# A change to a kernel

A Trainium2 kernel in raw Bass. Each change is traced through the code before it is run; then its result is given, and at the end why.

## The inputs

From the reference program:

~~~python
D_MODEL = 1024
BATCH = 1
SEQ = 256
DEPTH = 1
RET_HEADS = 8
RET_HEAD_DIM = 64
RET_WIDTH = RET_HEADS * RET_HEAD_DIM
RET_CHUNK = 128
MLA_HEADS = 8
MLA_NOPE_DIM = 64
MLA_ROPE_DIM = 32
MLA_V_DIM = 64
MLA_Q_RANK = 256
MLA_KV_RANK = 128
MLA_WIDTH = MLA_HEADS * MLA_V_DIM
MIX_WIDTH = RET_WIDTH + MLA_WIDTH
IN_WIDTH = 4 * RET_WIDTH + MLA_Q_RANK + MLA_KV_RANK + MLA_ROPE_DIM
D_FF = 2816
CONV_WIDTH = 3
Q_BLOCK = 128
ROPE_BASE = 10000.0
EPS = 1e-6
ATTN_GROUPS = ((128, 1), (512, 4), (2048, 16))
ATTN_HEADS_PER_GROUP = 8
ATTN_HEAD_DIM = 64
ATTN_BLOCK = 128
N_ATTN_HEADS = len(ATTN_GROUPS) * ATTN_HEADS_PER_GROUP
ATTN_QKV_WIDTH = 3 * N_ATTN_HEADS * ATTN_HEAD_DIM
ATTN_OUT = ATTN_HEADS_PER_GROUP * ATTN_HEAD_DIM
GLA_HEADS = 4
GLA_DK = D_MODEL // 2
GLA_DV = D_MODEL
GLA_HK = GLA_DK // GLA_HEADS
GLA_HV = GLA_DV // GLA_HEADS
GLA_GATE_RANK = 16
GLA_TAU = 16.0
GLA_CHUNK = 64
D_FF_2 = 4 * D_MODEL
N_BRANCHES = 2
D_IN = sum(_IN_SIZES)
def setup_inputs(seed=0):
    out = dict(first_inputs(seed))
    for name, value in second_inputs(seed + 1).items():
        if name != "x":
            out[name + "_2"] = value
    return out
def setup_inputs(seed=0):
    import zlib
    import numpy as np
    out = dict(_drawn_inputs(seed))
    spreads = {}
    factors = {'ret_gn_w': 5.306,
     'mla_q_norm_w': 8.0,
     'mla_kv_norm_w': 8.0,
     'ffn_norm_w': 3.346,
     'conv_b': 6.606,
     'norm1_g_2': 3.893,
     'attn_q_norm_g_2': 8.0,
     'attn_k_norm_g_2': 8.0,
     'gla_gate_bias_2': 4.11,
     'gla_out_norm_g_2': 8.0,
     'branch_gate_bias_2': 4.026,
     'norm2_g_2': 3.252}
    for name, (base, spread) in spreads.items():
        noise = np.random.default_rng([zlib.crc32(name.encode()), seed]).standard_normal(out[name].shape)
        drawn = base * np.exp(spread * noise) if base else spread * noise
        out[name] = __import__('jax').numpy.asarray(drawn.astype(out[name].dtype))
    for name, factor in factors.items():
        out[name] = (out[name] * factor).astype(out[name].dtype)
    return out
~~~

## The kernel

This version passes the check below. Parts that the changes do not touch are left out, as marked.

~~~python
from collections import namedtuple
from contextlib import ExitStack
import numpy as np
import concourse.bass as bass
from concourse import mybir
P = 128
F32 = mybir.dt.float32
F32R = mybir.dt.float32r
I32 = mybir.dt.int32
ALU = mybir.AluOpType
ACT = mybir.ActivationFunctionType
AX = mybir.AxisListType
TOKENS, D = 256, 1024
TT = TOKENS // P
# ... lines 15 to 18 left out
RH, RD = 8, 64
RW = RH * RD
MH, NOPE, PE_D, MV = 8, 64, 32, 64
# ... lines 22 to 41 left out
for _name, _n in (("attn_norm_w", 8), ("ffn_norm_w", 8), ("norm1_g_2", 8), ("norm2_g_2", 8),
                  ("branch_gate_bias_2", 16), ("ret_gn_w", 4), ("ones", 4), ("mla_q_norm_w", 2), ("mla_kv_norm_w", 1),
# ... lines 44 to 50 left out
C_IDENT = 0
C_INVF = C_IDENT + P
C_CAUSAL = C_INVF + 48
C_DECAY = C_CAUSAL + 3 * P
C_DIL = C_DECAY + RH * 3 * P
C_LEVEL = C_DIL + 9 * P
C_END = C_LEVEL + (LEVELS + 1) * P
def constants():
    t = np.zeros((P, C_END), np.float32)
    t[:, C_IDENT:C_IDENT + P] = np.eye(P)
    t[:, C_INVF:C_INVF + 32] = 10000.0 ** (-np.arange(0, 64, 2) / 64)
    t[:, C_INVF + 32:C_INVF + 48] = 10000.0 ** (-np.arange(0, 32, 2) / 32)
# ... lines 63 to 66 left out
    for h in range(RH):
        log_gamma = np.log1p(-(2.0 ** (-5.0 - h)))
        for n, shift in enumerate((0, P, 0)):
            d = shift + i[None, :] - i[:, None]
            at = C_DECAY + (3 * h + n) * P
            t[:, at:at + P] = np.where(d >= 0, np.exp(log_gamma * np.maximum(d, 0)), 0) * RD ** -0.5
# ... lines 73 to 96 left out
PARTS = ("x", "x_turned", "positions", "w_in", "w_uq", "w_ukv", "w_out", "w_up", "w_down", "final_norm_w", "w_in_2",
# ... lines 98 to 136 left out
SEMAPHORES = (
    "x_in first_x0 first_x1 first_x2 first_x3 first_w0 first_w1 first_w2 act_warm ident_in pos_in consts_in vecs_in fw_in gate_up_in levels_in dil_in out_stored "
    "hi_done lo_done mm_done acc_free0 acc_free1 "
    "act_chain dve_chain pool_chain "
    "ssq inverse_rms x_scaled x_turned h_hi_done h_lo_done x_added x_tiles tile_done "
# ... lines 142 to 148 stand in the diff
    "gla_e gla_qe gla_level gla_taken gla_o gla_go gla_ssq gla_ready gate_free gate_done "
    "go_turned go_hi go_lo "
    "att_squared att_ms root_guessed root_found att_scaled att_turned att_T "
    "att_scores att_masked att_exp att_normed att_turnedp att_pt att_pv oa_hi oa_lo "
    "mix_taken mix_ready mix_hi mix_lo "
# ... lines 154 to 156 left out
def two_blocks_kernel(nc, w, consts, out):
    with ExitStack() as ctx:
        def sb(name, shape, dt=F32):
            return ctx.enter_context(nc.sbuf_tensor(name, shape, dt))
        bank = ctx.enter_context(nc.psum_tensor("bank", [P, 8, 512], F32))
# ... lines 162 to 165 left out
        a_hi = sb("a_hi", [P, 12, TOKENS], F32R)
        a_lo = sb("a_lo", [P, 12, TOKENS], F32R)
# ... lines 168 to 172 left out
        st = sb("stats", [P, 96])
# ... lines 174 to 176 left out
        acc_free = (s.acc_free0, s.acc_free1)
# ... lines 178 to 183 left out
        def area(at, *dims):
            n = 1
            for d in dims:
                n *= d
            v = arena[:, at:at + n]
            if len(dims) == 2:
                return v.rearrange("p (a b) -> p a b", b=dims[1])
            if len(dims) == 3:
                return v.rearrange("p (a b c) -> p a b c", b=dims[1], c=dims[2])
            if len(dims) == 4:
                return v.rearrange("p (a b c d) -> p a b c d", b=dims[1], c=dims[2], d=dims[3])
            return v
        def column(name, k=0):
            r = VEC[name][0] + k
            return vec[:, r:r + 1]
# ... lines 199 to 205 left out
        def pair(c, width=512):
            return bank[:, 2 * (c % 2):2 * (c % 2) + 2, 0:width]
        xn = area(0, TT, D)
        proj = area(4096, TT, 2464)
        causal = area(9024, 3 * P)
        decay = area(9408, RH, 3 * P)
        q_pe = area(12480, TT, MH, PE_D)
        ret_w = area(12992, RH, 3 * P)
        ret_out = area(12992, TT, RW)
        sT = area(16064, 2, 2, 3 * P)
        mqT = area(17600, MH // 2, TOKENS)
        mkT = area(18624, MH // 2, TOKENS)
        qpT = area(19648, 2, TOKENS)
        kpT = area(20160, TOKENS)
        v_tok = area(20416, TT, MH * MV)
        k_pe = area(21440, TT, P)
        rqT = area(21696, RH // 2, TOKENS)
        rkT = area(22720, RH // 2, TOKENS)
# ... lines 224 to 226 left out
        rope_tmp = area(0, 2, RH * RD // 2)
# ... lines 228 to 230 left out
        angle = area(25280, 2, TT, 48)
        turns = area(25472, 2, TT, 48)
        pos_i = area(25664, TT)
        pos_f = area(25666, TT)
        invf = area(25668, 48)
# ... lines 236 to 276 left out
        def _(sp):
            def load_slab(slot, m, dst, src):
                if not isinstance(m, int) or m >= RAW:
                    sp.wait_ge(s.lo_done, m * 2 - 2 * RAW + 2)
                sp.dma_start(dst, src).then_inc(raw_in[slot], 16)
# ... lines 282 to 288 left out
                load_slab(m0 % RAW, m, raw[:, m0 % RAW, :].rearrange("p (k c) -> p k c", k=k), src)
            for q in range(4):
                at = 0 if q == 0 else KT + 2 * q * TOKENS
                end = KT + 2 * (q + 1) * TOKENS
                sp.dma_start(arena[:, 17600 + at:17600 + end], w.x_turned[:, at:end]).then_inc(first_x[q], 16)
# ... lines 294 to 304 stand in the diff
            sp.dma_start(causal, consts[:, C_CAUSAL:C_CAUSAL + 3 * P]).then_inc(s.consts_in, 16)
            sp.dma_start(decay, consts[:, C_DECAY:C_DIL].rearrange("p (h c) -> p h c", h=RH)).then_inc(s.consts_in, 16)
            for m in range(7, M_FF1):
                load(m)
            up = w.w_up[0].rearrange("(k p) c -> p k c", p=P)
# ... lines 310 to 312 left out
            with sp.Fori(0, CH1 // 2) as i:
# ... lines 314 to 320 left out
            sp.wait_ge(s.mm_done, 2 * M_FF1)
            sp.dma_start(fw, w.final_norm_w.rearrange("(o d) -> o d", o=1).to_broadcast([P, D])).then_inc(s.fw_in, 16)
            sp.dma_start(gate_up[0:16, :], w.gla_gate_up_2[0]).then_inc(s.gate_up_in, 16)
            sp.dma_start(levels, consts[:, C_LEVEL:C_END].rearrange("p (l c) -> p l c", c=P)).then_inc(s.levels_in, 16)
            for m in range(M_IN2 + 1, M_IN2 + 5):
                load(m)
            sp.wait_ge(s.x_added, 1)
            sp.dma_start(dil, consts[:, C_DIL:C_LEVEL]).then_inc(s.dil_in, 16)
# ... lines 329 to 333 left out
            with sp.Fori(0, CH2 // 3) as i:
# ... lines 335 to 339 left out
            for a in range(TT):
                sp.wait_ge(s.x_added, 2 + a)
                sp.dma_start(out[0].rearrange("(a p) d -> a p d", p=P)[a], x[:, a, :]).then_inc(s.out_stored, 16)
            sp.wait_ge(s.out_stored, 16 * TT)
        @block.gpsimd
        def _(gp):
            steps = 0
            def link(ins):
                nonlocal steps
                steps += 1
                ins.then_inc(s.pool_chain, 1)
                gp.wait_ge(s.pool_chain, steps)
            for n in range(2 * AG + 1):
# ... lines 353 to 355 left out
                for step in range(3):
                    link(nc.gpsimd.tensor_tensor(t, y, y, ALU.mult))
                    link(nc.gpsimd.tensor_tensor(t, t, v, ALU.mult))
                    link(nc.gpsimd.tensor_scalar(t, t, -0.5, 1.5, ALU.mult, ALU.add))
                    if step < 2:
                        link(nc.gpsimd.tensor_tensor(y, y, t, ALU.mult))
                nc.gpsimd.tensor_tensor(v, y, t, ALU.mult).then_inc(s.root_found, 1)
        @block.tensor
        def _(pe):
# ... lines 365 to 396 left out
            def chunk_rows(n, c, width, lhs, ready=None, halves=(0, 1, 2, 3), kn=2, free=None):
                if halves == LAST:
                    last_halves(n + 2, width, (4, 6), kn, lhs, [[(pair(c, width)[:, a], 0, width)] for a in range(TT)],
                                ready)
                    return
                for e in halves:
                    if e == 0:
                        pe.wait_ge(acc_free[c % 2], c // 2 if free is None else free)
                    half_rows(n + e, width, kn * e, kn, lhs, [[(pair(c, width)[:, a], 0, width)] for a in range(TT)],
# ... lines 406 to 437 left out
            def turn_tiles(count, src, done, banks=(4, 5, 6, 7), free=None):
                for k in range(count):
                    b = banks[k // 2]
                    if k % 2 == 0 and free:
                        free(k // 2)
                    for a in range(TT):
                        at = k % 2 * TOKENS + a * P
                        ins = turn(bank[:, b, at:at + P], src(a, k))
                    if k % 2 == 1 or k == count - 1:
                        ins.then_inc(done, 1)
# ... lines 448 to 458 left out
            pe.wait_ge(s.latents_lo, 2)
            pe.wait_ge(s.lo_done, 12)
            for a in range(TT):
                for k in range(2):
                    q = (10 + k) % RING
                    ins = passes(bank[:, 6, a * 256:(a + 1) * 256], a_hi[:, k, a * P:(a + 1) * P],
                                 a_lo[:, k, a * P:(a + 1) * P], w_hi[:, q, 512:768], w_lo[:, q, 512:768], k == 0, k == 1)
            ins.then_inc(s.uq_pe_done, 1)
            pe.wait_ge(s.acc_free1, 1)
            for j in range(MH // 2):
                for k in range(2):
                    q = (10 + k) % RING
                    ins = passes(bank[:, 2 + j // 2, j % 2 * TOKENS:(j % 2 + 1) * TOKENS], w_hi[:, q, j * P:(j + 1) * P],
                                 w_lo[:, q, j * P:(j + 1) * P], a_hi[:, k, :], a_lo[:, k, :], k == 0, k == 1)
            ins.then_inc(s.mm_done, 2)
            pe.wait_ge(s.lo_done, 13)
            for j in range(MH // 2):
                q = 12 % RING
                ins = passes(bank[:, 4 + j // 2, j % 2 * TOKENS:(j % 2 + 1) * TOKENS], w_hi[:, q, j * P:(j + 1) * P],
                             w_lo[:, q, j * P:(j + 1) * P], a_hi[:, 2, :], a_lo[:, 2, :], True, True)
            ins.then_inc(s.mm_done, 1)
            pe.wait_ge(s.acc_free1, 2)
# ... lines 481 to 491 left out
            def unit(n, u, k, c, lhs, first, last):
# ... lines 493 to 495 left out
                for a in range(TT):
                    ins = passes(pair(c)[:, a], lhs[0][:, k, a * P:(a + 1) * P], lhs[1][:, k, a * P:(a + 1) * P],
# ... lines 498 to 501 left out
            def fill_units(count):
                for _ in range(count):
                    i = filled[0]
                    filled[0] += 1
                    if i == 0:
                        pe.wait_ge(s.mla_peT, 1)
                    if i == 8:
                        pe.wait_ge(s.acc_free0, 4)
                    unit(16 + i // 2, i % 2, i % 8, 7 + i // 8, h, i % 8 == 0, i % 8 == 7)
            def mla_score(j):
                if j == 0:
                    pe.wait_ge(s.mla_peT, 1)
                    pe.wait_ge(s.acc_free1, 3)
# ... lines 515 to 539 left out
            def mla_value(j):
                pe.wait_ge(s.mla_pt, 2 * j + 2)
                pe.wait_ge(s.mla_inverse, j + 1)
                if j >= 1:
                    pe.wait_ge(s.mla_o, j)
# ... lines 545 to 549 left out
                for a in range(TT):
                    for e in range(2):
                        at = 32 + 4 * j + 2 * e + a
                        ins = nc.tensor.matmul(bank[e * MV:(e + 1) * MV, 7, TOKENS + a * P:TOKENS + (a + 1) * P],
                                               st[:, at:at + 1].to_broadcast([P, MV]), ident[:], start=True, stop=True)
                ins.then_inc(s.mla_pv, 1)
            def ret_score(j):
                if j == 0:
                    pe.wait_ge(s.ret_kT, 1)
                else:
                    pe.wait_ge(s.ret_masked, 2 * j)
                for part in range(2):
                    for e in range(2):
                        r = e * RD
                        q_, k_ = rqT[r:r + RD, j, :], rkT[r:r + RD, j, :]
                        if part == 0:
                            nc.tensor.matmul(bank[:, 2 + e, 0:2 * P], k_[:, 0:P], q_, start=True, stop=True)
                        else:
                            ins = nc.tensor.matmul(bank[:, 2 + e, 2 * P:3 * P], k_[:, P:2 * P], q_[:, P:2 * P], start=True,
                                                   stop=True)
                ins.then_inc(s.ret_scores, 1)
            unit(15, 0, 6, 2, h, False, False)
# ... lines 572 to 578 stand in the diff
                    pe.wait_ge(s.ret_roped, 1)
                    turn_tiles(4, lambda a, k: proj[:, a, k * P:(k + 1) * P], s.ret_q_turned, (2, 3))
                if j == 3:
                    ret_score(0)
                fill_units(1)
                mla_turn(2 * j + 1)
                if j + 1 < MH // 2:
                    mla_score(j + 1)
                if j == 2:
                    pe.wait_ge(s.ret_qT, 1)
                    pe.wait_ge(s.ret_roped, 2)
                    turn_tiles(4, lambda a, k: proj[:, a, 512 + k * P:640 + k * P], s.ret_k_turned, (2, 3))
                if j == 3:
# ... lines 592 to 606 stand in the diff
                nc.tensor.matmul(o[1], w_[:, 2 * P:3 * P], v[1], start=False, stop=True).then_inc(s.ret_o_head, 1)
            pe.wait_ge(s.acc_free0, 5)
# ... lines 609 to 618 stand in the diff
            last_halves(30, 512, (0, 2), 2, al, [[(pair(C_OUT + 1)[:, a], 0, 512)] for a in range(TT)])
            turn_x(xn, lambda a: pe.wait_ge(s.x_scaled, a + 1))
            ready = h_ready(1)
            def ff1_up(n, e, i=None, j0=None, ready=None):
                for v in range(2):
                    if i is not None or j0 >= 1:
# ... lines 625 to 634 left out
            pe.wait_ge(s.acc_free1, 5)
# ... lines 636 to 653 left out
            pe.wait_ge(s.acc_free1, 6)
            pe.wait_ge(s.inverse_rms, 2)
# ... lines 656 to 662 left out
            for a in range(TT):
                ins = nc.tensor.matmul(bank[0:16, 3, a * P:(a + 1) * P],
                                       st[:, 8 + a:9 + a].to_broadcast([P, 16]), ident[:], start=True, stop=True)
            ins.then_inc(s.pa_done, 1)
            chunk_rows(n2 + 10, C_GLA + 3, 512, h, halves=(0, 1))
            pe.wait_ge(s.acc_free1, 7)
# ... lines 669 to 673 left out
            turn_tiles(4, lambda a, k: gqk[:, 0, a, k * P:(k + 1) * P], s.gla_turned, (4, 5))
# ... lines 675 to 677 left out
            turn_tiles(4, lambda a, k: gqk[:, 1, a, k * P:(k + 1) * P], s.gla_turned, (6, 7))
            chunk_rows(n2 + 14, C_GLA + 4, 512, h)
            pe.wait_ge(s.gla_qT, 1)
            for a in range(TT):
                ins = nc.tensor.matmul(bank[:, 4, a * P:(a + 1) * P],
                                       st[:, 8 + a:9 + a].to_broadcast([P, P]), ident[:], start=True, stop=True)
            ins.then_inc(s.row_done, 1)
            def turn_heads(t):
# ... lines 686 to 691 left out
                turn_tiles(4, lambda a, k: a_tok[:, t % 3, a, k * P:(k + 1) * P], s.att_turned, (6, 7))
# ... lines 693 to 727 left out
            def fill(parts):
                for _ in range(parts):
# ... lines 730 to 732 left out
                    if part == 0:
                        pe.wait_ge(s.lo_done, n + 1)
                        if f == 0:
                            pe.wait_ge(s.acc_free1, 13)
# ... lines 737 to 787 left out
            for v in range(AH):
# ... lines 789 to 796 left out
                else:
                    pe.wait_ge(s.gla_ready, 1)
                    pe.wait_ge(s.att_masked, 2 * AH)
                    turn_tiles(4, lambda a, k: go[:, a, k * P:(k + 1) * P], s.go_turned, (4, 5))
                fill(2 if parts == 2 else 3)
                if v + 1 == AH:
                    turn_tiles(4, lambda a, k: go[:, a, 512 + k * P:640 + k * P], s.go_turned, (0, 1))
# ... lines 804 to 806 left out
            oa_both, go_both = (a_hi, a_lo), (a_hi[:, 4:12, :], a_lo[:, 4:12, :])
# ... lines 808 to 844 left out
        def _(act):
            chain = [0]
            def link(ins):
                chain[0] += 1
                ins.then_inc(s.act_chain, 1)
                act.wait_ge(s.act_chain, chain[0])
            def split_hi(n, size, cols, i=None):
# ... lines 852 to 862 left out
                nc.scalar.copy(dst, raw_half(m % RAW, half, size, cols)).then_inc(s.hi_done, 1)
            def hi(*ns, i=None):
                for n in ns:
                    _, size, cols = table[n // 2] if n // 2 in table else (None, HALF, ffn_columns(n // 2))
                    split_hi(n, size, cols, i)
            def evacuate(dst, src, c, mm, func=ACT.Copy, rms=None):
                act.wait_ge(s.mm_done, mm)
                if rms is None:
                    ins = nc.scalar.activation(dst, src, func)
                else:
                    for a in range(TT):
                        ins = nc.scalar.activation(dst[:, a], src[:, a], func, scale=st[:, rms + a:rms + a + 1])
                ins.then_inc(acc_free[c % 2], 1)
            def mean_squares():
# ... lines 877 to 879 left out
                ins.then_inc(s.ssq, 1)
# ... lines 881 to 890 left out
            nc.scalar.copy(st[:, 95:96], st[:, 94:95])
# ... lines 892 to 894 left out
                    for k in (2 * q, 2 * q + 1):
                        ins = nc.scalar.activation(h_hi[:, k, :], xT[:, k, :], ACT.Copy, scale=gain0[:, k:k + 1])
                    ins.then_inc(s.h_hi_done, 1)
                hi(q)
            hi(4, 5)
# ... lines 900 to 905 stand in the diff
            for a in range(TT):
                nc.scalar.activation(xn[:, a, 0:QR], proj[:, a, 2048:2304], ACT.Square, scale=QR ** -0.5,
                                     accum_out=st[:, 4 + a:5 + a])
            for a in range(TT):
# ... lines 910 to 931 stand in the diff
            nc.scalar.activation(flat(qpT), bank[:, 2, :], ACT.Copy, scale=-QK ** -0.5)
            nc.scalar.copy(kpT, bank[:, 3, 0:TOKENS]).then_inc(s.mla_peT, 1)
            hi(17, 18)
            def weights(j):
                for e in range(2):
                    hd = 2 * j + e
                    act.wait_ge(s.mla_masked, hd + 1)
                    for a in range(TT):
                        row = sT[:, j % 2, e, 0:P] if a == 0 else sT[:, j % 2, e, P:3 * P]
                        at = 2 * hd + a
                        ins = nc.scalar.activation(row, row, ACT.Exp, scale=-1.0, bias=st[:, 16 + at:17 + at],
                                                   accum_out=st[:, 32 + at:33 + at])
                    ins.then_inc(s.mla_exp, 1)
            def mla_weights_back(hd):
# ... lines 946 to 948 left out
                nc.scalar.copy(pT[:, hd % 2, :], bank[:, 6, 0:3 * P]).then_inc(s.mla_pt, 1)
            def inverse_rows(j):
                act.wait_ge(s.mla_pv, j + 1)
                if j >= 1:
                    act.wait_ge(s.mla_o, j)
                nc.scalar.copy(mla_row, bank[:, 7, TOKENS:2 * TOKENS]).then_inc(s.mla_rows, 1)
            def out_hi_mla(j):
                act.wait_ge(s.mla_o, j + 1)
                nc.scalar.copy(a_hi[:, 4 + j, :], o_mla[:, j % 2, :]).then_inc(s.mla_hi, 1)
            weights(0)
            evacuate(proj[:, :, 512:1024], pair(2), 2, 16, rms=2)
# ... lines 960 to 963 left out
            weights(1)
            inverse_rows(0)
            hi(21)
            out_hi_mla(0)
            mla_weights_back(2)
# ... lines 969 to 977 stand in the diff
            nc.scalar.copy(flat(rqT), flat(bank[:, 2:4, :])).then_inc(s.ret_qT, 1)
            hi(24)
            mla_weights_back(5)
            weights(3)
            act.wait_ge(s.ret_k_turned, 2)
            nc.scalar.copy(flat(rkT), flat(bank[:, 2:4, :])).then_inc(s.ret_kT, 1)
            inverse_rows(2)
            hi(25)
            out_hi_mla(2)
            mla_weights_back(6)
            hi(26)
            mla_weights_back(7)
            inverse_rows(3)
# ... lines 991 to 998 stand in the diff
            hi(29, 30)
            turned_hi(a_hi, 0, 4, s.mixed_turned, 0, lambda k: column("ret_gn_w", k), s.mixed_hi, (6, 7))
            hi(31)
            hi(32, 33)
            act.wait_ge(s.acc_free1, 5)
# ... lines 1004 to 1011 left out
            ins.then_inc(s.ssq, 1)
            hi(34, 35)
            turned_hi(h_hi, 0, KT, s.x_turned, 0, lambda k: column("ffn_norm_w", k), s.h_hi_done)
# ... lines 1015 to 1025 left out
            def up_copy(e, v, mm):
                act.wait_ge(s.mm_done, mm)
                nc.scalar.copy(up1[:, v, e, :].rearrange("p (f t) -> p f t", f=2),
                               bank[:, 2 * v:2 * v + 2, TOKENS:2 * TOKENS]).then_inc(s.ffn_low, 1)
            def ff1_chunk(j, e, mm, split1, split2, split3):
# ... lines 1031 to 1041 left out
                nc.scalar.copy(flat(a_hi[:, 2 * e:2 * e + 2, :]), act1[:, e, :]).then_inc(s.act_hi_done, 1)
# ... lines 1043 to 1056 left out
            turned_hi(h_hi, 0, KT, s.x_turned, 4, lambda k: column("norm1_g_2", k), s.h_hi_done, IN2_BANKS)
# ... lines 1058 to 1062 left out
            act.wait_ge(s.inverse_rms, 2)
            evacuate(gqk[:, 0], pair(C_GLA), C_GLA, n2 + 4, rms=8)
            hi(n2 + 8, n2 + 9, n2 + 10, n2 + 11)
            evacuate(gqk[:, 1], pair(C_GLA + 1), C_GLA + 1, n2 + 8, rms=8)
# ... lines 1067 to 1070 left out
            for hd in range(GH):
                ins = nc.scalar.activation(z[:, hd * TOKENS:(hd + 1) * TOKENS],
                                           bank[:, 6 + hd // 2, hd % 2 * TOKENS:(hd % 2 + 1) * TOKENS], ACT.Identity,
                                           bias=column("gla_gate_bias_2", hd))
            ins.then_inc(s.gla_z, 1)
            hi(n2 + 16, n2 + 17)
            evacuate(gv[:, :, 0:512], pair(C_GLA + 3), C_GLA + 3, n2 + 14, rms=8)
            act.wait_ge(s.gla_z, 1)
            link(nc.scalar.activation(soft, z, ACT.Abs))
            link(nc.scalar.activation(soft, soft, ACT.Exp, scale=-1.0))
# ... lines 1081 to 1083 left out
            evacuate(gv[:, :, 512:1024], pair(C_GLA + 4), C_GLA + 4, n2 + 18, rms=8)
            def level_decay(t):
                act.wait_ge(s.gla_diff, t + 1)
                nc.scalar.activation(z, z, ACT.Exp, scale=1.0 / 16).then_inc(s.gla_e, 1)
            def heads_out(t):
# ... lines 1089 to 1091 left out
                nc.scalar.activation(dst.rearrange("p (b k) t -> p b (k t)", b=2), bank[:, 6:8, :], ACT.Copy,
                                     scale=column(("attn_q_norm_g_2", "attn_k_norm_g_2")[t % 3])).then_inc(s.att_T, 1)
            for t in range(3 * AG + 2):
# ... lines 1095 to 1100 left out
                if t >= 3 * AG:
                    at = 512 * (t - 3 * AG)
                    evacuate(silu_r[:, :, at:at + 512], pair(C_ATT + t), C_ATT + t, n + 4, ACT.Silu, rms=8)
                else:
                    dst = av[:, :, g * 512:g * 512 + 512] if part == 2 else a_tok[:, part]
                    evacuate(dst, pair(C_ATT + t), C_ATT + t, n + 4, rms=8)
# ... lines 1107 to 1116 left out
            for a in range(TT):
                act.wait_ge(s.gla_o, a + 1)
                nc.scalar.copy(go[:, a, :], flat(bank[:, 4 + 2 * a:6 + 2 * a, :])).then_inc(s.gla_go, 1)
# ... lines 1120 to 1135 left out
            def weights_back(u, part):
# ... lines 1137 to 1140 left out
                nc.scalar.copy(ppT[:, u % 2, 3 * P * part:3 * P * (part + 1)], bank[:, 6, 0:3 * P]).then_inc(s.att_pt, 1)
# ... lines 1142 to 1168 left out
            def mixed_hi(q):
                act.wait_ge(s.mix_ready, q + 1)
                nc.scalar.copy(flat(h_hi[:, 2 * q:2 * q + 2, :]), mix[:, 0, q % 2, :]).then_inc(s.mix_hi, 1)
# ... lines 1172 to 1187 left out
            turned_hi(h_hi, 0, KT, s.x_turned, 8, lambda k: column("norm2_g_2", k), s.h_hi_done)
            mean_squares()
            def ff2_chunk(j, e, mm, split1, split2):
                act.wait_ge(s.mm_done, mm)
                nc.scalar.copy(up2[:, e, :].rearrange("p (f t) -> p f t", f=2),
# ... lines 1193 to 1195 left out
                nc.scalar.copy(flat(a_hi[:, 2 * e:2 * e + 2, :]), square2[:, e, :]).then_inc(s.up_hi, 1)
# ... lines 1197 to 1209 left out
        def _(dve):
            chain = [0]
            def link(ins):
                chain[0] += 1
                ins.then_inc(s.dve_chain, 1)
                dve.wait_ge(s.dve_chain, chain[0])
            def lo(*ns, i=None):
                for n in ns:
                    _, size, cols = table[n // 2] if n // 2 in table else (None, HALF, ffn_columns(n // 2))
                    dve.wait_ge(s.hi_done, n + 1 if i is None else i * 12 + n + 1)
                    dst, h = w_lo[:, n % RING, 0:size], w_hi[:, n % RING, 0:size].bitcast(F32)
                    if cols:
                        dst = dst.rearrange("p (k c) -> p k c", c=cols // 2)
                        h = h.rearrange("p (k c) -> p k c", c=cols // 2)
                    nc.vector.tensor_tensor(dst, raw_half(n // 2 % RAW, n % 2, size, cols), h, ALU.subtract).then_inc(
                        s.lo_done, 1)
            def root_guess(v, src, y, t):
                link(nc.vector.tensor_scalar(v, src, EPS, None, ALU.add))
                link(nc.vector.tensor_scalar(t.bitcast(I32), v.bitcast(I32), 1, None, ALU.arith_shift_right))
                return nc.vector.tensor_scalar(y.bitcast(I32), t.bitcast(I32), -1, ROOT_GUESS, ALU.mult, ALU.add)
            def inverse_root(v, src=None, done=None, count=None):
                n = v.shape[1]
                y, t = newton[:, 0, 0:n], newton[:, 1, 0:n]
                link(root_guess(v, v if src is None else src, y, t))
                for step in range(3):
                    link(nc.vector.scalar_tensor_tensor(t, y, -0.5, v, ALU.mult, ALU.mult))
                    link(nc.vector.tensor_tensor(t, t, y, ALU.mult))
                    ins = nc.vector.scalar_tensor_tensor(y if step < 2 else v, t, 1.5, y, ALU.add, ALU.mult)
                    if step < 2 or done is None:
                        link(ins)
                if done is not None:
                    ins.then_inc(done, 1)
                    dve.wait_ge(done, count)
# ... lines 1243 to 1245 left out
            def turned_lo(dst, dst_hi, at, count, hi_done, before, gain, done, banks=(4, 5, 6, 7)):
                for k in range(count):
                    if k % 2 == 0:
                        dve.wait_ge(hi_done, before + k // 2 + 1)
                    ins = nc.vector.scalar_tensor_tensor(
                        dst[:, at + k, :], bank[:, banks[k // 2], k % 2 * 256:k % 2 * 256 + 256], gain(k),
                        dst_hi[:, at + k, :].bitcast(F32), ALU.mult, ALU.subtract)
                    if k % 2 == 1 or k == count - 1:
                        ins.then_inc(done, 1)
            def rotate(t, heads, width, lane, a):
                half = width // 2
                x1, x2 = t[:, a, :, 0:half], t[:, a, :, half:width]
                cos, sin = [angle[:, f, a, lane:lane + half].rearrange("p (o f) -> p o f", o=1).to_broadcast(
                    [P, heads, half]) for f in range(2)]
                t1, t2 = [rope_tmp[:, f, 0:heads * half].rearrange("p (h f) -> p h f", f=half) for f in range(2)]
                nc.vector.tensor_tensor(t1, x1, sin, ALU.mult)
                nc.vector.tensor_tensor(t2, x2, sin, ALU.mult)
                nc.vector.tensor_tensor(x1, x1, cos, ALU.mult)
                link(nc.vector.tensor_tensor(x2, x2, cos, ALU.mult))
                nc.vector.tensor_tensor(x1, x1, t2, ALU.subtract)
                return nc.vector.tensor_tensor(x2, x2, t1, ALU.add)
            nc.vector.memset(st[:, 94:95], 0.0).then_inc(s.act_warm, 1)
            for q in range(4):
                if q == 0:
# ... lines 1270 to 1272 left out
                    link(ins)
# ... lines 1274 to 1277 left out
                                                         h_hi[:, k, :].bitcast(F32), ALU.mult, ALU.subtract)
                ins.then_inc(s.h_lo_done, 1)
                lo(q)
            dve.wait_ge(s.vecs_in, 16)
            fn, n1g = VEC["final_norm_w"][0], VEC["norm1_g_2"][0]
# ... lines 1283 to 1288 stand in the diff
                for t in range(2):
                    ins = nc.vector.tensor_scalar(angle[:, t, a, :], invf, pos_f[:, a:a + 1], None, ALU.mult)
            link(ins)
# ... lines 1292 to 1307 stand in the diff
                nc.vector.tensor_scalar(proj[:, a, 2048:2304], proj[:, a, 2048:2304], st[:, 4 + a:5 + a], None, ALU.mult)
# ... lines 1309 to 1336 stand in the diff
                    dve.wait_ge(s.consts_in, 32)
                if j >= 2:
                    dve.wait_ge(s.mla_turned, 2 * j - 2)
                for e in range(2):
                    for a in range(TT):
                        at, cols = 16 + 4 * j + 2 * e + a, slice(0, P) if a == 0 else slice(P, 3 * P)
                        ins = nc.vector.tensor_tensor_reduce(sT[:, j % 2, e, cols], bank[:, 4 + e, cols], causal[:, cols],
                                                             1.0, FAR, ALU.add, ALU.min, st[:, at:at + 1])
# ... lines 1345 to 1349 left out
            def over_sums(j):
# ... lines 1351 to 1353 left out
                nc.vector.tensor_tensor(o_mla[:, j % 2, :], bank[:, 7, 0:TOKENS], mla_row, ALU.mult).then_inc(s.mla_o, 1)
            def out_lo_mla(j):
                dve.wait_ge(s.mla_hi, j + 1)
                nc.vector.tensor_tensor(a_lo[:, 4 + j, :], o_mla[:, j % 2, :], a_hi[:, 4 + j, :].bitcast(F32),
                                        ALU.subtract).then_inc(s.mla_lo, 1)
            def ret_masks(*heads):
                for hd in heads:
                    if hd % 2 == 0:
                        dve.wait_ge(s.ret_scores, hd // 2 + 1)
                    nc.vector.tensor_tensor(ret_w[:, hd, :], bank[:, 2 + hd % 2, 0:3 * P], decay[:, hd, :],
                                            ALU.mult).then_inc(s.ret_masked, 1)
# ... lines 1365 to 1368 left out
            dve.wait_ge(s.ret_roped, 1)
            link(rotate(ret_k, RH, RD, 0, 0))
# ... lines 1371 to 1377 left out
            rotate(ret_k, RH, RD, 0, 1).then_inc(s.ret_roped, 1)
# ... lines 1379 to 1393 left out
            over_sums(3)
            ret_masks(4, 5)
            out_lo_mla(3)
            ret_masks(6, 7)
            lo(27)
# ... lines 1399 to 1409 stand in the diff
            nc.vector.tensor_tensor(ret_out, proj[:, :, 0:512], proj[:, :, 1536:2048], ALU.mult)
            dve.wait_ge(s.ret_sq, 1)
            link(nc.vector.tensor_reduce(st[:, 64:80].rearrange("p (a h) -> p a h", a=2),
                                         xn[:, :, 0:512].rearrange("p a (h c) -> p a h c", c=RD), AX.X, ALU.add))
            inverse_root(st[:, 64:80])
            for a in range(TT):
                y = ret_out[:, a, :].rearrange("p (h c) -> p h c", c=RD)
                ins = nc.vector.tensor_tensor(y, y, var[:, a].to_broadcast([P, RH, RD]), ALU.mult)
            ins.then_inc(s.ret_y, 1)
            lo(28, 29)
            turned_lo(a_lo, a_hi, 0, 4, s.mixed_hi, 0, lambda k: column("ret_gn_w", k), s.mixed_lo, (6, 7))
            lo(30, 31)
            def add_chunk(c, first, mm):
                dve.wait_ge(s.mm_done, mm)
                xc = x[:, :, 512 * (c - first):512 * (c - first) + 512]
                nc.vector.tensor_tensor(xc, pair(c), xc, ALU.add).then_inc(acc_free[c % 2], 1)
            lo(32, 33)
            add_chunk(C_OUT, C_OUT, 30)
            def add_tile(c, first, a, count, done):
                dve.wait_ge((s.tile_done, s.mm_done)[a], count)
                xc = x[:, a, 512 * (c - first):512 * (c - first) + 512]
                nc.vector.tensor_tensor(xc, pair(c)[:, a], xc, ALU.add).then_inc(done, 1)
            add_tile(C_OUT + 1, C_OUT, 0, 1, s.x_tiles)
            add_tile(C_OUT + 1, C_OUT, 1, 32, s.acc_free0)
            dve.wait_ge(s.ssq, 3)
            link(nc.vector.tensor_tensor(st[:, 2:4], st[:, 0:2], st[:, 10:12], ALU.add))
            inverse_root(st[:, 2:4])
            scale_x(0)
            scale_x(1)
            turned_lo(h_lo, h_hi, 0, KT, s.h_hi_done, 3, lambda k: column("ffn_norm_w", k), s.h_lo_done)
# ... lines 1440 to 1442 left out
            def up_sum(j, e, v):
                dve.wait_ge(s.ffn_low, j * 2 + v + 1)
                u = up1[:, v, e, :].rearrange("p (f t) -> p f t", f=2)
                nc.vector.tensor_tensor(u, bank[:, 2 * v:2 * v + 2, 0:TOKENS], u, ALU.add).then_inc(s.ffn_summed, 1)
            def convolve(j, e, v):
                dve.wait_ge(s.taps, j * 2 + v + 1)
                for f in range(2):
                    u, y = up1[:, v, e, f * 256:f * 256 + 256], conv[:, v, e, f * 256:f * 256 + 256]
                    ins = nc.vector.scalar_tensor_tensor(y[:, 1:256], u[:, 0:255], tap(j, CW1 + 22 * v + f), y[:, 1:256],
                                                         ALU.mult, ALU.add)
                ins.then_inc(s.tap1, 1)
                dve.wait_ge(s.tap1, j * 2 + v + 1)
                for f in range(2):
                    u, y = up1[:, v, e, f * 256:f * 256 + 256], conv[:, v, e, f * 256:f * 256 + 256]
                    ins = nc.vector.scalar_tensor_tensor(y[:, 2:256], u[:, 0:254], tap(j, CW0 + 22 * v + f), y[:, 2:256],
                                                         ALU.mult, ALU.add)
                ins.then_inc((s.gate_conv, s.val_conv)[v], 1)
            def ff1_chunk(j, e, split1, split2, split3):
# ... lines 1461 to 1470 left out
                nc.vector.tensor_tensor(flat(a_lo[:, 2 * e:2 * e + 2, :]), act1[:, e, :],
                                        flat(a_hi[:, 2 * e:2 * e + 2, :]).bitcast(F32), ALU.subtract).then_inc(
# ... lines 1473 to 1485 left out
            def add_down(nth, mm, done, inverse_ms=None):
                for a in range(TT):
                    dve.wait_ge((s.tile_done, s.mm_done)[a], (nth, mm)[a])
                    y = flat(bank[:, 4 + 2 * a:6 + 2 * a, :])
                    if inverse_ms is None:
                        ins = nc.vector.tensor_tensor(x[:, a, :], y, x[:, a, :], ALU.add)
                    else:
                        ins = nc.vector.scalar_tensor_tensor(x[:, a, :], y, inverse_ms[a], x[:, a, :], ALU.mult, ALU.add)
                    ins.then_inc(done, 1)
            add_down(2, 2 * M_IN2, s.x_tiles)
            turned_lo(h_lo, h_hi, 0, KT, s.h_hi_done, 7, lambda k: column("norm1_g_2", k), s.h_lo_done, IN2_BANKS)
            lo(n2 + 2, n2 + 3)
            dve.wait_ge(s.ssq, 4)
            inverse_root(st[:, 2:4], st[:, 0:2])
# ... lines 1500 to 1505 left out
            dve.wait_ge(s.ssq, 5)
            inverse_root(st[:, 8:10], st[:, 0:2])
            nc.vector.tensor_tensor(st[:, 8:10], st[:, 8:10], st[:, 2:4], ALU.mult).then_inc(s.inverse_rms, 1)
            lo(*range(n2 + 6, n2 + 12))
            dve.wait_ge(s.pa_done, 1)
            link(nc.vector.tensor_copy(paT[0:16, :], bank[0:16, 3, 0:TOKENS]))
            nc.vector.tensor_tensor(paT[0:16, :], bank[0:16, 2, 0:TOKENS], paT[0:16, :], ALU.mult).then_inc(
                s.acc_free1, 1)
            link(nc.vector.memset(resets, 1.0))
# ... lines 1515 to 1520 left out
            link(nc.vector.scalar_tensor_tensor(z, z, 0.0, soft, ALU.min, ALU.subtract))
            link(nc.vector.tensor_tensor_scan(run, resets, z, 0.0, ALU.mult, ALU.add))
# ... lines 1523 to 1544 left out
            for t in range(3 * AG + 2):
# ... lines 1546 to 1559 left out
                if heads:
# ... lines 1561 to 1565 left out
                    nc.vector.tensor_reduce(v, asq.rearrange("p a (h c) -> p a h c", c=AD), AX.X,
                                            ALU.add).then_inc(s.att_ms, 1)
# ... lines 1568 to 1586 left out
            def out_lo(a):
                dve.wait_ge(s.oa_hi, a + 1)
                nc.vector.tensor_tensor(a_lo[:, 0:4, a * P:(a + 1) * P], bank[:, 7, :].rearrange("p (k t) -> p k t", k=4),
                                        a_hi[:, 0:4, a * P:(a + 1) * P].bitcast(F32), ALU.subtract).then_inc(s.oa_lo, 1)
# ... lines 1591 to 1642 left out
            def mixed(q, mm):
# ... lines 1644 to 1650 left out
                nc.vector.tensor_tensor(mix[:, 0, q % 2, :], mix[:, 0, q % 2, :], mix[:, 1, q % 2, :],
                                        ALU.add).then_inc(s.mix_ready, 1)
# ... lines 1653 to 1671 left out
            dve.wait_ge(s.ssq, 6)
            link(nc.vector.tensor_scalar(st[:, 2:4], st[:, 0:2], EPS, None, ALU.add))
            nc.vector.reciprocal(st[:, 2:4], st[:, 2:4])
            def ff2_chunk(j, e, split1, split2):
                dve.wait_ge(s.up_low, j + 1)
                u = up2[:, e, :].rearrange("p (f t) -> p f t", f=2)
                nc.vector.tensor_tensor(u, first_up(j)[:, :, 0:TOKENS], u, ALU.add).then_inc(s.up_summed, 1)
# ... lines 1679 to 1683 left out
                nc.vector.tensor_tensor(flat(a_lo[:, 2 * e:2 * e + 2, :]), square2[:, e, :],
                                        flat(a_hi[:, 2 * e:2 * e + 2, :]).bitcast(F32), ALU.subtract).then_inc(
# ... lines 1686 to 1698 left out
def kernel(**inputs):
# ... lines 1700 to 1720 left out
    consts = nc.dram_tensor("constants", (P, C_END), F32, kind="ExternalInput").ap()
# ... lines 1722 to 1725 left out
~~~

## The check

Each version is built for the chip and then run in the instruction-level simulator with its race detector on. The run must end, and the outputs must be finite and agree with the reference within bounds. A version can fail by a data race, a semaphore race, a deadlock, NaN or inf, wrong values, a read of memory that it has not written, or a refusal by the build. The simulator fills memory that was never written with NaN and refuses most reads of bytes that still belong to an earlier tile. The race detector takes semaphore waits and drains, with what follows from them, as order. Queue order serves between TensorE's matmuls and transposes, except in the row-tile case below; on another engine it does not order a compute instruction's write after an earlier compute instruction's read, whatever the distance. It also counts as data races, when nothing orders them, two engines on one PSUM bank and 32-partition quadrant, reads included; two matmuls from different row tiles of one tiling mode into one bank and quadrant; and two Pool instructions in which different Q7 cores both read or both write the same 16 partitions, the cores being counted from each operand's start partition. A wait on an engine's compute instruction covers its earlier compute instructions. Most reads of SBUF or PSUM bytes last written under another tensor's name are refused, padding included.

## Change 1, to the kernel above

~~~diff
--- before.py
+++ after.py
@@ -142,7 +142,7 @@
     "trig_arg trig latent_scaled latents_turned latents_hi latents_lo "
     "uq_pe_done mla_q_ready mla_pe_turned mla_peT mla_scores mla_masked mla_exp "
     "mla_turned mla_pt mla_inverse mla_pv mla_rows mla_o mla_hi mla_lo "
-    "ret_roped ret_q_turned ret_k_turned ret_qT ret_kT ret_scores ret_masked ret_o_head ret_copied "
+    "ret_roped ret_q_turned ret_k_turned ret_qT ret_kT ret_scores ret_masked ret_o_head "
     "ret_centred ret_sq ret_y mixed_turned mixed_hi mixed_lo "
     "ffn_low ffn_summed taps tap1 gate_conv val_conv gate_silu act_ready act_hi_done act_lo_done "
     "gla_turned gla_qT gla_kT pa_done row_done row_taken gla_logits gla_z  gla_soft gla_diff "
@@ -294,11 +294,11 @@
                 sp.dma_start(raw[:, q // 2, q % 2 * 832:q % 2 * 832 + 832].rearrange("p (k c) -> p k c", c=416),
                              table[q // 2][0][:, q % 2 * 2:q % 2 * 2 + 2]).then_inc(raw_in[1] if q == 3 else first_w[q], 16)
             load(2)
+            sp.dma_start(pos_i.bitcast(I32), w.positions).then_inc(s.pos_in, 16)
+            sp.dma_start(invf, consts[:, C_INVF:C_INVF + 48]).then_inc(s.pos_in, 16)
             sp.dma_start(x[:], w.x[0].rearrange("(a p) d -> p a d", p=P)).then_inc(s.x_in, 16)
             load(3)
             sp.dma_start(ident[:], consts[:, C_IDENT:C_IDENT + P]).then_inc(s.ident_in, 16)
-            sp.dma_start(pos_i.bitcast(I32), w.positions).then_inc(s.pos_in, 16)
-            sp.dma_start(invf, consts[:, C_INVF:C_INVF + 48]).then_inc(s.pos_in, 16)
             load(4)
             load(5)
             load(6)
@@ -572,7 +572,7 @@
             mla_score(0)
             unit(15, 1, 7, 2, h, False, True)
             for j in range(MH // 2):
-                fill_units(1)
+                fill_units(2 if j == 0 else 1)
                 mla_turn(2 * j)
                 if j == 2:
                     pe.wait_ge(s.acc_free1, 4)
@@ -592,15 +592,15 @@
                     ret_score(1)
                 fill_units(1)
                 mla_value(j)
-                if j == 3:
-                    ret_score(2)
-                fill_units(1)
+                if j + 1 < MH // 2:
+                    fill_units(1)
+            ret_score(2)
             ret_score(3)
             pe.wait_ge(s.mla_masked, MH)
             for hd in range(RH):
                 pe.wait_ge(s.ret_masked, hd + 1)
                 v = [proj[:, a, 1024 + hd * RD:1024 + (hd + 1) * RD] for a in range(TT)]
-                o = [bank[:, 4 + a, hd * RD:(hd + 1) * RD] for a in range(TT)]
+                o = [bank[:, 4 + hd // 4, a * 256 + hd % 4 * RD:a * 256 + (hd % 4 + 1) * RD] for a in range(TT)]
                 w_ = ret_w[:, hd, :]
                 nc.tensor.matmul(o[0], w_[:, 0:P], v[0], start=True, stop=True)
                 nc.tensor.matmul(o[1], w_[:, P:2 * P], v[0], start=True, stop=False)
@@ -609,10 +609,11 @@
             for i in range(8):
                 if i < 4:
                     pe.wait_ge(s.mla_lo, i + 1)
+                if i == 7:
+                    pe.wait_ge(s.mla_o, MH // 2)
+                    pe.wait_ge(s.ret_y, 1)
+                    turn_tiles(4, lambda a, k: ret_out[:, a, k * P:(k + 1) * P], s.mixed_turned, (6, 7))
                 unit(24 + i // 2, i % 2, 4 + i % 4, C_OUT + (i < 4), al, i % 4 == 0, False)
-            pe.wait_ge(s.mla_o, MH // 2)
-            pe.wait_ge(s.ret_y, 1)
-            turn_tiles(4, lambda a, k: ret_out[:, a, k * P:(k + 1) * P], s.mixed_turned, (6, 7))
             for e in range(2):
                 half_rows(28 + e, 512, 2 * e, 2, al, [[(pair(C_OUT)[:, a], 0, 512)] for a in range(TT)], False, e == 1,
                           lambda k: pe.wait_ge(s.mixed_lo, k // 2 + 1) if k % 2 == 0 else None)
@@ -900,6 +901,8 @@
             act.wait_ge(s.x_in, 16)
             mean_squares()
             hi(6, 7)
+            act.wait_ge(s.trig_arg, 1)
+            nc.scalar.activation(angle, angle, ACT.Sin).then_inc(s.trig, 1)
             act.wait_ge(s.inverse_rms, 1)
             evacuate(proj[:, :, 2048:2464], pair(0, 416), 0, 4, rms=2)
             act.wait_ge(s.acc_free0, 1)
@@ -910,22 +913,19 @@
                 ins = nc.scalar.activation(xn[:, a, QR:QR + KVR], proj[:, a, 2304:2432], ACT.Square,
                                            scale=KVR ** -0.5, accum_out=st[:, 6 + a:7 + a])
             ins.then_inc(s.ssq, 1)
-            hi(8, 9)
-            act.wait_ge(s.trig_arg, 1)
-            nc.scalar.activation(angle, angle, ACT.Sin).then_inc(s.trig, 1)
-            nc.scalar.activation(st[:, 95:96], column("ones"), ACT.Exp)
-            hi(10, 11)
+            hi(8, 9, 10, 11)
             evacuate(proj[:, :, 0:512], pair(1), 1, 8, rms=2)
             turned_hi(a_hi, 0, 3, s.latents_turned, 0,
                       lambda k: column("mla_q_norm_w", k) if k < 2 else column("mla_kv_norm_w"), s.latents_hi)
             hi(12, 13)
             act.wait_ge(s.uq_pe_done, 1)
             nc.scalar.copy(q_pe.rearrange("p a h c -> p (a h c)"), bank[:, 6, :]).then_inc(s.acc_free1, 1)
+            nc.scalar.activation(st[:, 95:96], column("ones"), ACT.Exp)
+            hi(14)
             act.wait_ge(s.mm_done, 12)
             nc.scalar.activation(flat(mqT), flat(bank[:, 2:4, :]), ACT.Copy, scale=-QK ** -0.5).then_inc(s.acc_free0, 1)
-            hi(14)
+            hi(15)
             evacuate(flat(mkT), flat(bank[:, 4:6, :]), 5, 13)
-            hi(15)
             evacuate(v_tok, bank[:, 6:8, :], 6, 14)
             hi(16)
             act.wait_ge(s.mla_pe_turned, 1)
@@ -969,9 +969,9 @@
             hi(22)
             mla_weights_back(3)
             weights(2)
+            evacuate(proj[:, :, 1024:1536], pair(7), 7, 20, rms=2)
             inverse_rows(1)
             hi(23)
-            evacuate(proj[:, :, 1024:1536], pair(7), 7, 20, rms=2)
             out_hi_mla(1)
             mla_weights_back(4)
             act.wait_ge(s.ret_q_turned, 2)
@@ -991,8 +991,6 @@
             evacuate(proj[:, :, 1536:2048], pair(8), 8, 24, ACT.Silu, rms=2)
             out_hi_mla(3)
             hi(27)
-            act.wait_ge(s.ret_o_head, RH)
-            nc.scalar.copy(proj[:, :, 0:512], bank[:, 4:6, :]).then_inc(s.ret_copied, 1)
             hi(28)
             act.wait_ge(s.ret_centred, 1)
             nc.scalar.activation(xn[:, :, 0:512], proj[:, :, 0:512], ACT.Square, scale=RD ** -0.5).then_inc(s.ret_sq, 1)
@@ -1283,6 +1281,7 @@
             nc.vector.tensor_tensor(vec[:, n1g:n1g + KT], vec[:, n1g:n1g + KT], vec[:, fn:fn + KT], ALU.mult)
             nc.vector.tensor_scalar(column("attn_q_norm_g_2"), column("attn_q_norm_g_2"), -AD ** -0.5, None, ALU.mult)
             lo(4, 5)
+            angle_f, turns_f = area(25280, 4 * 48), area(25472, 4 * 48)
             dve.wait_ge(s.pos_in, 32)
             link(nc.vector.tensor_copy(pos_f, pos_i.bitcast(I32)))
             for a in range(TT):
@@ -1292,16 +1291,16 @@
             for t, turn_ in enumerate((0.25, 0.0)):
                 ins = nc.vector.tensor_scalar(turns[:, t], angle[:, t], 0.15915494309189535, turn_, ALU.mult, ALU.add)
             link(ins)
-            dve.wait_ge(s.ssq, 1)
-            inverse_root(st[:, 2:4], st[:, 0:2], s.inverse_rms, 1)
-            lo(6)
-            angle_f, turns_f = area(25280, 4 * 48), area(25472, 4 * 48)
             link(nc.vector.tensor_scalar(turns_f, turns_f, MAGIC, None, ALU.add))
             link(nc.vector.tensor_scalar(turns_f, turns_f, MAGIC, None, ALU.subtract))
             for part in TWO_PI:
                 link(nc.vector.scalar_tensor_tensor(angle_f, turns_f, -part, angle_f, ALU.mult, ALU.add))
             link(nc.vector.tensor_scalar(angle[:, 0], angle[:, 0], 1.5707963267948966, None, ALU.add))
             nc.vector.tensor_scalar(angle_f, angle_f, 3.1415925, -3.1415925, ALU.min, ALU.max).then_inc(s.trig_arg, 1)
+            lo(6)
+            dve.wait_ge(s.ssq, 1)
+            inverse_root(st[:, 2:4], st[:, 0:2], s.inverse_rms, 1)
+            lo(7, 8)
             dve.wait_ge(s.ssq, 2)
             inverse_root(st[:, 4:8])
             for a in range(TT):
@@ -1309,28 +1308,27 @@
                 ins = nc.vector.tensor_scalar(proj[:, a, 2304:2432], proj[:, a, 2304:2432], st[:, 6 + a:7 + a], None,
                                               ALU.mult)
             ins.then_inc(s.latent_scaled, 1)
-            lo(7, 8, 9)
+            lo(9, 10)
+            turned_lo(a_lo, a_hi, 0, 3, s.latents_hi, 0,
+                      lambda k: column("mla_q_norm_w", k) if k < 2 else column("mla_kv_norm_w"), s.latents_lo)
+            lo(11)
             dve.wait_ge(s.trig, 1)
             key_pe = proj[:, :, 2432:2464].rearrange("p a (h c) -> p a h c", h=1)
             link(rotate(key_pe, 1, PE_D, 32, 0))
             link(rotate(key_pe, 1, PE_D, 32, 1))
             nc.vector.tensor_copy(k_pe.rearrange("p a (o c) -> p a o c", c=PE_D),
                                   key_pe.to_broadcast([P, TT, 4, PE_D]))
-            lo(10, 11)
-            turned_lo(a_lo, a_hi, 0, 3, s.latents_hi, 0,
-                      lambda k: column("mla_q_norm_w", k) if k < 2 else column("mla_kv_norm_w"), s.latents_lo)
-            lo(12)
+            lo(12, 13)
             ret_q, ret_k = [proj[:, :, c:c + 512].rearrange("p a (h c) -> p a h c", c=RD) for c in (0, 512)]
-            dve.wait_ge(s.acc_free1, 1)
-            link(rotate(ret_q, RH, RD, 0, 0))
-            lo(13)
             dve.wait_ge(s.acc_free1, 2)
             link(rotate(q_pe, MH, PE_D, 32, 0))
             rotate(q_pe, MH, PE_D, 32, 1).then_inc(s.mla_q_ready, 1)
-            lo(14)
+            lo(14, 15)
             dve.wait_ge(s.mla_q_ready, 1)
+            link(rotate(ret_q, RH, RD, 0, 0))
+            lo(16)
             rotate(ret_q, RH, RD, 0, 1).then_inc(s.ret_roped, 1)
-            lo(15, 16, 17)
+            lo(17)
             def masked_scores(j):
                 dve.wait_ge(s.mla_scores, j + 1)
                 if j == 0:
@@ -1399,11 +1397,15 @@
             oh = proj[:, :, 0:512].rearrange("p a (h c) -> p a h c", c=RD)
             mean = st[:, 48:64].rearrange("p (a h o) -> p a h o", a=2, o=1)
             var = st[:, 64:80].rearrange("p (a h o) -> p a h o", a=2, o=1)
-            dve.wait_ge(s.ret_copied, 1)
-            link(nc.vector.tensor_reduce(st[:, 48:64].rearrange("p (a h) -> p a h", a=2), oh, AX.X, ALU.add))
+            summed = [bank[:, 4 + r, :].rearrange("p (a h c) -> p a h c", a=2, c=RD) for r in range(2)]
+            for r in range(2):
+                dve.wait_ge(s.ret_o_head, 4 * r + 4)
+                link(nc.vector.tensor_reduce(st[:, 48:64].rearrange("p (a h) -> p a h", a=2)[:, :, 4 * r:4 * r + 4],
+                                             summed[r], AX.X, ALU.add))
             link(nc.vector.tensor_scalar(st[:, 48:64], st[:, 48:64], -1.0 / RD, None, ALU.mult))
-            for a in range(TT):
-                ins = nc.vector.tensor_tensor(oh[:, a], oh[:, a], mean[:, a].to_broadcast([P, RH, RD]), ALU.add)
+            for r in range(2):
+                ins = nc.vector.tensor_tensor(oh[:, :, 4 * r:4 * r + 4, :], summed[r],
+                                              mean[:, :, 4 * r:4 * r + 4].to_broadcast([P, TT, 4, RD]), ALU.add)
             ins.then_inc(s.ret_centred, 1)
             dve.wait_ge(s.ret_centred, 1)
             dve.wait_ge(s.acc_free0, 5)
~~~

### Trace

1. Diff in order.
 - `SEMAPHORES`: `ret_copied` dropped.
 - SP: `pos_i` and `invf` loads (`pos_in`) move before `x` and `load(3)`.
 - PE loop: `fill_units(2 if j == 0 else 1)`, last fill skipped at j=3; `ret_score(2)` moves outside the loop.
 - PE retention output: banks become `4 + hd // 4`.
 - PE: the `mixed_turned` transposes (banks 6, 7) move before unit i=7.
 - ACT: Sin moves up; Exp on `st[:, 95:96]` moves down; `hi(14)`, `hi(15)` move up; the pair(7) evacuation precedes `inverse_rows(1)`; the `ret_copied` copy goes.
 - DVE: the trig chain runs before `inverse_rms`; `lo` calls and rotations are reordered; the mean and centring read PSUM directly.

2. SP loads. Does an earlier write to `pos_i` (25664) or `invf` (25668) hit other data? The `x_turned` slabs end at 17600 + 8 + 8·256 = 19656, if KT is 8 as the 1024 columns give. Two increments of 16 meet one wait of 32, so neither alone can satisfy it. Closed.

3. Trig. ACT now blocks at `act.wait_ge(s.trig_arg, 1)` after `hi(6, 7)`. Can DVE be waiting on ACT there? DVE reaches `trig_arg` after `lo(4, 5)` and `pos_in` only; `lo(6)` and the `ssq` wait come after. `ssq` 1 is issued by ACT before `hi(6, 7)`. The `angle` and `turns` chain is linked at each step, and `angle_f` is now named before its first use. DVE reads Sin's result after `dve.wait_ge(s.trig, 1)`. No cycle.

4. DVE `lo(7, 8)` now precedes `ssq` 2. It needs `hi(8)`, which ACT issues after the evacuation at mm 4 and the Squares; these need lo_done 4 and `inverse_rms`, both earlier. `lo(9, 10)` needs `hi(10)`, issued before ACT's wait for mm 8, and mm 8 needs lo_done 8, already given. `turned_lo` then waits `latents_hi`: ACT does `evacuate(..., 1, 8)` and `turned_hi`, whose transposes need `latent_scaled`, already given. `lo(11)` follows, and PE's query up-projection waits lo_done 12 and `latents_lo` 2. The lines where PE puts the latents transposes are left out; the printed waits have no cycle.

5. Rotations. `ret_q` lost `dve.wait_ge(s.acc_free1, 1)`. Is its write by ACT still ordered? `dve.wait_ge(s.acc_free1, 2)` stands earlier and counts evacuation c=1 and then the `q_pe` copy. `rope_tmp` (0..511) is shared: the q_pe rotation on a=1 ends in `mla_q_ready`, and `dve.wait_ge(s.mla_q_ready, 1)` precedes the ret_q rotation. The ret_q rotation on a=1 ends in `ret_roped`, awaited before `ret_k`. ACT's Squares into `xn` finished before `ssq` 2. All ordered.

6. ACT `hi(14)` before mm 12, and `hi(15)` before mm 13. Could a ring slot wait for a later matmul? RING is in left-out lines; rows 10 and 11 must coexist, and PE reaches mm 12 and 13 on `lo_done` 12 and 13, `latents_lo` and `acc_free1` 1, which need none of `hi(14)` or `hi(15)`. The Exp on column 95 reads `ones`; ACT is already behind `inverse_rms`, which follows DVE's `vecs_in` wait.

7. Fill count. Before: 4 per j, 16. Now 5, 4, 4, 3 = 16. First trips: i0, i1, turn(0), i2, turn(1), score(1), i3, value(0), i4. Middle j=1: i5, turn(2), i6, turn(3), score(2), i7, value(1), i8. Last j=3: i13, turn(6), ret_score(0), i14, turn(7), ret_score(1), i15, value(3). i8 waits `acc_free0` 4, given by pair(2) right after `weights(0)` (counts: c0, mqT, v_tok, pair(2)). i0..i7 use banks 2, 3 after `mla_peT`; i8 on use banks 0, 1.
 Row 17 is now needed before turn(1): `lo(17)` precedes every masked score. Row 19 is needed before turn(3) and score(2) rather than after score(2). DVE's `lo(18)`, `lo(19)` and the later ones up to 26 lie in left-out lines, so whether one stands behind `masked_scores(2)` is not visible. This stays a residual risk.

8. Pair(7): `evacuate(..., 7, 20)` now precedes `inverse_rows(1)`. mm 20 comes from i7, which sits after score(2) and before value(1). ACT's previous item, `weights(2)`, needs score(2) only. Does PE between score(2) and i7 need `inverse_rows(1)`? No; value(1) needs `mla_o` 1, which rests on `inverse_rows(0)`. PE's `acc_free1` 4 at j=2 is then met by this evacuation.

9. Retention output. Heads 0..3 go to bank 4, columns a·256 + (hd%4)·64; heads 4..7 to bank 5. Head 0 occupies 0..63 and 256..319; head 3 ends at 511. Each o[1] start is followed at once by its accumulating matmul, so no other start falls in between. By the Trainium skill's PSUM page, a start clears bits, not data, over the bank, so finished heads survive. Both banks are free: `pe.wait_ge(s.mla_masked, MH)` covers DVE's score reads.

10. DVE reads. For r=0 it waits `ret_o_head` 4 and reads bank 4 while PE writes bank 5: different banks, no collision. For r=1 it waits 8. Shapes: `summed[r]` is [P,2,4,64], reduced to [P,2,4] at heads 4r..4r+3; the broadcast mean is [P,2,4,64], `oh` likewise. Only one input is in PSUM, which the skill's PSUM page allows VectorE.
 Writing `oh` over proj 0:512: PE's ret_q transposes precede `ret_o_head` 8 in PE order. `ret_out` overlaps `ret_w` (12992..14016); its DVE write comes after the wait of 8, so PE has read the masks. The next printed PE use of banks 4 and 5 follows `x_scaled`, later on DVE. No printed line still uses `ret_copied`.

11. Transposes before i=7. `ret_y` needs `ret_sq`, which needs `hi(28)` and `ret_centred`; `lo(27)` precedes the centring. Does any of these need mm 28, now delayed? A ring holding at least rows 10 and 11 lets `hi(28)` run on mm 27, given by units i=4 and 5. Bank 7 is covered by `mla_o` 4, bank 6 by value(3)'s `mla_pt` 8. Units i=4..7 accumulate in banks 2, 3, free since `ret_masked` 8; ACT's mixed write lands in a_hi rows 0..3, while unit 7 reads row 7.

12. Forecast. The riskiest new access is DVE's direct read of banks 4 and 5, closed by `dve.wait_ge(s.ret_o_head, 4 * r + 4)` and the bank split by `hd // 4`. What remains is a possible deadlock if an unseen `lo` stands behind a score that now waits on it. A pass is expected.

Verdict before the run: it passes the check (chance of passing: 82 in 100).

### Result

The version passed the check.

## Why change 1 passed

A near version failed with a data race:

~~~text
PsumBankConflict: PSUM bank conflict (core 0): DVE READ(bank) and the earlier PE WRITE(bank) both use PSUM bank 4, partitions 0-31, and nothing orders them: the earlier instruction is PE instruction #456 and engine DVE is only synchronized with PE instructions through #446.
Prior Instruction I-1103 :  PE Matmult wait:S[ret_masked]>=8 out=[dt.float32@bank_set+2496:[[4096, 128], [1, 64]]] in=[dt.float32@arena_set+5568:[[26016, 128], [1, 64]], dt.float32@arena_set+15680:[[26016, 128], [1, 128]]] start_tensor_calc=True stop_tensor_calc=True tile_size=(128, 128) tile_position=(0, 0) 
[cut]
~~~

From that version to this one:

~~~diff
--- before.py
+++ after.py
@@ -601,5 +601,5 @@
                 pe.wait_ge(s.ret_masked, hd + 1)
                 v = [proj[:, a, 1024 + hd * RD:1024 + (hd + 1) * RD] for a in range(TT)]
-                o = [bank[:, 4 + a, hd * RD:(hd + 1) * RD] for a in range(TT)]
+                o = [bank[:, 4 + hd // 4, a * 256 + hd % 4 * RD:a * 256 + (hd % 4 + 1) * RD] for a in range(TT)]
                 w_ = ret_w[:, hd, :]
                 nc.tensor.matmul(o[0], w_[:, 0:P], v[0], start=True, stop=True)
@@ -1398,12 +1398,13 @@
             mean = st[:, 48:64].rearrange("p (a h o) -> p a h o", a=2, o=1)
             var = st[:, 64:80].rearrange("p (a h o) -> p a h o", a=2, o=1)
-            summed = bank[:, 4:6, :].rearrange("p a (h c) -> p a h c", c=RD)
+            summed = [bank[:, 4 + r, :].rearrange("p (a h c) -> p a h c", a=2, c=RD) for r in range(2)]
             for r in range(2):
                 dve.wait_ge(s.ret_o_head, 4 * r + 4)
                 link(nc.vector.tensor_reduce(st[:, 48:64].rearrange("p (a h) -> p a h", a=2)[:, :, 4 * r:4 * r + 4],
-                                             summed[:, :, 4 * r:4 * r + 4, :], AX.X, ALU.add))
+                                             summed[r], AX.X, ALU.add))
             link(nc.vector.tensor_scalar(st[:, 48:64], st[:, 48:64], -1.0 / RD, None, ALU.mult))
-            for a in range(TT):
-                ins = nc.vector.tensor_tensor(oh[:, a], summed[:, a], mean[:, a].to_broadcast([P, RH, RD]), ALU.add)
+            for r in range(2):
+                ins = nc.vector.tensor_tensor(oh[:, :, 4 * r:4 * r + 4, :], summed[r],
+                                              mean[:, :, 4 * r:4 * r + 4].to_broadcast([P, TT, 4, RD]), ALU.add)
             ins.then_inc(s.ret_centred, 1)
             dve.wait_ge(s.ret_centred, 1)
~~~

The riskiest new access is DVE's `tensor_reduce` straight from PSUM after `dve.wait_ge(s.ret_o_head, 4 * r + 4)`. At r=0 that wait covers heads 0 to 3 only, while PE goes on to heads 4 to 7. What keeps this right is the destination `bank[:, 4 + hd // 4, ...]`: heads 0 to 3 fill bank 4, heads 4 to 7 fill bank 5, and `summed[r]` reads just bank 4 + r.

The near version ran with `bank[:, 4 + a, hd * RD:(hd + 1) * RD]`, so every head wrote both banks. The message names a PE write at `bank_set+2496`, which is 4·512 + 448: bank 4, head 7, a=0. Its operands agree: 5568 = 4096 + 1024 + 448 in `proj`, 15680 = 12992 + 7·384 in `ret_w`. With three matmuls a head, #446 ends head 3 and #456 is head 7's first. DVE ordered only through #446 is therefore the r=0 reduce; the columns were disjoint, the bank shared.

The rule, stated by the checker and the message, is one bank and quadrant for two engines without order. The Trainium skill's PSUM page calls the same overlap a hardware error, even at disjoint columns. In the kernel before the change, ACT waited `act.wait_ge(s.ret_o_head, RH)` before its copy, so no read met a later head.

The trace in hindsight. The forecast was right. Steps 9 and 10 decided it, by placing heads 0 to 3 in bank 4 and pairing each wait with one bank. One step has a false word: step 8 says "`weights(2)`, needs score(2) only", but `masked_scores(2)` also waits `mla_turned` 2, which earlier PE turns give, so its conclusion holds. The fill count 5, 4, 4, 3 = 16 recounts correctly. Steps 4, 6, 7 and 11 leaned on left-out lines; the pass settles in the simulator step 7's doubt about an unseen `lo` behind a score. Behaviour on a chip was not run.

To carry over. When a consumer of PSUM is allowed to start after part of a loop, check that the matmuls still to come, unless something orders them after its read, write no bank and quadrant it reads; disjoint columns in one bank are not enough.
